# A change to a kernel

A Trainium2 kernel in raw Bass. Each change is traced through the code before it is run; then its result is given, and at the end why.

## The inputs

From the reference program:

~~~python
D_MODEL = 1024
BATCH = 1
SEQ = 256
DEPTH = 1
RET_WIDTH = D_MODEL
RET_HEADS = 8
RET_HEAD_DIM = RET_WIDTH // RET_HEADS
RET_CHUNK = 128
ROPE_BASE = 10000.0
LRU_WIDTH = D_MODEL
LRU_BLOCKS = 8
LRU_BLOCK_DIM = LRU_WIDTH // LRU_BLOCKS
LRU_C = 8.0
CONV_WIDTH = 4
MIX_WIDTH = RET_WIDTH + LRU_WIDTH
IN_SPLITS = (RET_WIDTH, 2 * RET_WIDTH, 3 * RET_WIDTH, 4 * RET_WIDTH, 4 * RET_WIDTH + LRU_WIDTH)
IN_WIDTH = 4 * RET_WIDTH + 2 * LRU_WIDTH
NORM_EPS = 1e-6
DEPTH_2 = 2
CTX_LEN = 256
GRID_W = 64
N_BRANCH = 3
BRANCH_W = D_MODEL // 2
HEAD_DIM = 64
ML_HEADS = 4
ML_HEAD_DIM = BRANCH_W // ML_HEADS
ML_CHUNK = 64
GQA_HEADS = BRANCH_W // HEAD_DIM
GQA_KV_HEADS = 2
GQA_GROUP = GQA_HEADS // GQA_KV_HEADS
NA_HEADS = BRANCH_W // HEAD_DIM
NA_WIN_R = 8
NA_WIN_C = 16
Q_BLOCK = 128
ROPE_THETA = 10000.0
FFN_DIM = ((8 * D_MODEL // 3 + 127) // 128) * 128
CONV_K = 3
EPS = 1e-6
IN_SPLITS_2 = tuple(sum(IN_SIZES[:i + 1]) for i in range(len(IN_SIZES) - 1))
def setup_inputs(seed=0):
    out = dict(first_inputs(seed))
    for name, value in second_inputs(seed + 1).items():
        if name != "x":
            out[name + "_2"] = value
    return out
def setup_inputs(seed=0):
    import zlib
    import numpy as np
    out = dict(_drawn_inputs(seed))
    spreads = {}
    factors = {'conv_b': 2.829,
     'gate_a_b': 34.225,
     'gate_x_b': 23.445,
     'g_post_ffn_2': 2.762,
     'g_ml_out_2': 3.097,
     'g_q_2': 8.0,
     'g_k_2': 8.0,
     'na_rpb_2': 25.557,
     'conv_b_2': 5.458}
    for name, (base, spread) in spreads.items():
        noise = np.random.default_rng([zlib.crc32(name.encode()), seed]).standard_normal(out[name].shape)
        drawn = base * np.exp(spread * noise) if base else spread * noise
        out[name] = jnp.asarray(drawn.astype(out[name].dtype))
    for name, factor in factors.items():
        out[name] = (out[name] * factor).astype(out[name].dtype)
    return out
~~~

## The kernel

This version passes the check below. Parts that the changes do not touch are left out, as marked.

~~~python
from contextlib import ExitStack
import numpy as np
import concourse.bass as bass
from concourse import mybir
F32 = mybir.dt.float32
F32R = mybir.dt.float32r
ACT = mybir.ActivationFunctionType
ALU = mybir.AluOpType
AX = mybir.AxisListType
P = 128
D = 1024
KD = D // P
T = 256
NT = T // P
TT = 2 * T
COLS = 512
KP = 2
RING = 4
# ... lines 19 to 25 stand in the diff
MH = 4
AH = 8
HD = 64
BW = 512
FF = 2816
FB = FF // P
# ... lines 32 to 66 left out
def stream():
    out = chunk("w_in", 0, 0, 12)
    for first, end in ((KD, 2 * KD), (0, KD // 2), (KD // 2, KD)):
        for c in range(2):
            out += [("w_out", 0, c, k) for k in range(first, end, KP)]
    for l in range(LAYERS):
        out += chunk("w_in_2", l, 0, 9)
        for b in range(3):
            for half in range(2):
                out += chunk("w_in_2", l, 9 + 2 * b + half, 10 + 2 * b + half)
                out += chunk("w_branch", l, 2 * b + half, 2 * b + half + 1, BW // P)
        out += chunk("w_out_2", l, 0, 2)
        out += chunk("w_up", l, 0, FB // 2)
        out += chunk("w_down", l, 0, 2, FB)
    return out
# ... lines 82 to 95 stand in the diff
    es = ExitStack()
    base = (nc.sbuf_base + 31) // 32 * 32
    KB = 1024
    def sb(name, shape, at, dt=F32):
# ... lines 100 to 103 left out
    w_raw = sb("w_raw", [P, RING, KP * COLS], 48 * KB)
    w_hi = sb("w_hi", [P, RING, KP, COLS], 64 * KB, F32R)
    w_lo = sb("w_lo", [P, RING, KP, COLS], 80 * KB, F32R)
    R = 96 * KB
# ... lines 108 to 130 left out
    S = R
# ... lines 132 to 134 left out
    aq = sb("aq", [P, 2 * NT, BW], S)
# ... lines 136 to 145 left out
    gkT = sb("gkT", [P, 2, TT], R + 64.0625 * KB)
# ... lines 147 to 157 left out
    at = [C]
# ... lines 159 to 182 left out
    junk_mix = sb("junk_mix", [P, 4, COLS], R + 48.0625 * KB)
    junk_ffn = sb("junk_ffn", [P, 4, COLS], 32 * KB)
# ... lines 185 to 191 left out
    bank = [es.enter_context(nc.psum_tensor(f"bank{b}", [P, 512], F32)) for b in range(8)]
    bank_filled = [es.enter_context(nc.semaphore(f"bank_filled{b}")) for b in range(8)]
# ... lines 194 to 200 stand in the diff
    rot_loaded = es.enter_context(nc.semaphore("rot_loaded"))
    gatew_loaded = es.enter_context(nc.semaphore("gatew_loaded"))
    decay_loaded = es.enter_context(nc.semaphore("decay_loaded"))
    rowg_loaded = es.enter_context(nc.semaphore("rowg_loaded"))
    x_loaded = [es.enter_context(nc.semaphore(f"x_loaded{t}")) for t in range(NT)]
    ctx_loaded = es.enter_context(nc.semaphore("ctx_loaded"))
    gout_loaded = es.enter_context(nc.semaphore("gout_loaded"))
    bias_loaded = [es.enter_context(nc.semaphore(f"bias_loaded{s}")) for s in range(4)]
    out_stored = es.enter_context(nc.semaphore("out_stored"))
    c_loaded = es.enter_context(nc.semaphore("c_loaded"))
    mod_loaded = [es.enter_context(nc.semaphore(f"mod_loaded{s}")) for s in range(MOD_SLOTS)]
    mod_used = es.enter_context(nc.semaphore("mod_used"))
    class Counter:
        def __init__(self, name):
            self.name, self.sem, self.n = name, es.enter_context(nc.semaphore(name)), 0
# ... lines 216 to 302 left out
    pieces = [0]
    def take(pe, key, pool="rot"):
# ... lines 305 to 311 left out
    def filled(key):
# ... lines 313 to 337 left out
    class Steps:
# ... lines 339 to 353 left out
        def mark(self, counter, key):
            plan[(counter.name, key)] = self.at
    A, W = Steps("act_chain"), Steps("dve_chain")
    with nc.Block() as block:
        @block.sync
        def _(sp):
            sp.dma_start(tab[:], tab_in).then_inc(tab_loaded, 16)
            sp.dma_start(vec[:], vec_in).then_inc(vec_loaded, 16)
            after = mod_after()
            m = 0
# ... lines 364 to 370 stand in the diff
                    sp.dma_start(c_rows[:], c_in).then_inc(c_loaded, 16)
                if p == 2 * RING - 1:
                    sp.dma_start(gatew[:], gatew_in).then_inc(gatew_loaded, 16)
                if p == 4 * RING - 1:
                    sp.dma_start(decay[:], decay_in).then_inc(decay_loaded, 16)
                    sp.dma_start(rowg[:], rowg_in).then_inc(rowg_loaded, 16)
                while m < len(after) and after[m] <= p:
                    if m >= MOD_SLOTS:
                        sp.wait_ge(mod_used, m - MOD_SLOTS + 1)
                    sp.dma_start(mod_w[:, m % MOD_SLOTS, :], mods_in[m]).then_inc(mod_loaded[m % MOD_SLOTS], 16)
                    m += 1
        @block.gpsimd
        def _(pool):
            def split_lo(i, s, first):
# ... lines 385 to 396 stand in the diff
                for s in range(RING):
                    split_lo(i, s, False)
        @block.tensor
        def _(pe):
            def gemm(banks, tiles, x_hi, x_lo, weights_stationary, beside=None, inputs=None,
# ... lines 402 to 404 left out
                n = tiles // KP
                at = pieces[0]
                order = [([p], banks) for p in range(n - RING if by_bank else n)]
                if by_bank:
                    order += [(range(n - RING, n), [bank_]) for bank_ in banks]
                for some, of in order:
                    for p in some:
                        s = (at + p) % RING
# ... lines 413 to 419 stand in the diff
                            if key not in held:
                                held[key] = take(pe, key, pool) if opens else psum(key)
                            for i, (oc, wc, xcols) in enumerate(subs):
                                for kk in range(KP):
                                    k = p * KP + kk
                                    for t, (w, x) in enumerate(((w_hi, x_hi), (w_hi, x_lo), (w_lo, x_hi))):
# ... lines 426 to 430 left out
                            if key == banks[-1][0]:
# ... lines 432 to 434 left out
                            elif p == n - 1 and closes:
                                mm.then_inc(*filled(key))
# ... lines 437 to 447 left out
            def gemm_tok(key, tts, x_hi, x_lo, tiles=KD, cols=COLS, at=0, **more):
                per = 512 // cols
                banks = []
# ... lines 451 to 457 left out
            for g in range(KD // 2):
# ... lines 459 to 463 left out
                mm.then_inc(*filled(("xT", g)))
            xs = slice(0, T)
            def gate(n):
# ... lines 467 to 471 left out
                mm.then_inc(*filled(("gate", n)))
            def ret_scores(h):
# ... lines 474 to 478 left out
                mm.then_inc(*filled(("rs", h)))
            def ret_out(h):
# ... lines 481 to 486 left out
                mm.then_inc(*filled(("ro", h)))
            def ret_turn(h):
# ... lines 489 to 492 left out
                mm.then_inc(*filled(("ry", h)))
# ... lines 494 to 523 left out
            def out_last():
                at = pieces[0]
                for t in range(NT):
                    for c in range(2):
                        key = (("out", c), t)
                        for p in range(2):
                            n = at + 2 * c + p
# ... lines 531 to 537 stand in the diff
                                for i, (w, x) in enumerate(((w_hi, mix_hi), (w_hi, mix_lo), (w_lo, mix_hi))):
                                    mm = pe.matmul(psum(key)[:], x[:, k, t * P:(t + 1) * P], w[:, n % RING, kk, :],
# ... lines 540 to 542 left out
                        if t == NT - 1:
                            plan[("filled", key)] = ("piece", 0, at + 2 * (c + 1), at + 2 * (c + 1))
                        else:
                            mm.then_inc(*filled(key))
                            b, count = plan[("filled", key)][1:3]
                            plan[("filled", key)] = ("bank", b, count, at + 1)
# ... lines 549 to 567 left out
            for c in range(2):
                gemm_tok(("out", c), [0, 1], mix_hi, mix_lo, tiles=4, opens=False, closes=False,
                         inputs=None if c else lambda p: drained_at(("ry", KP * p + KP - 1)))
            out_last()
            def norm_T(l, which, tts):
                for t in tts:
                    pe.wait_ge(*xn_ready.at((l, which, t)))
                for k in range(KD):
# ... lines 576 to 578 left out
                    mm.then_inc(*filled(("nT", l, which, k)))
            def normed(l, which):
                return lambda p: hT_ready.at((l, which, KP * p + KP - 1))
            def spread(l, which, sets):
                pe.wait_ge(*gcol_ready.at((l, which)))
                for s in sets:
                    for half in range(2):
# ... lines 586 to 590 left out
                        mm.then_inc(*filled(("spread", l, which, s, half)))
            for l in range(LAYERS):
                last = l == LAYERS - 1
                every = slice(0, TT)
                tts = list(range(4))
                q_tts = [2, 3] if last else tts
# ... lines 597 to 599 left out
                def turn_heads():
                    for t in q_tts:
                        pe.wait_ge(*aq_ready.at((l, t)))
                    for j in range(4):
# ... lines 604 to 606 left out
                        mm.then_inc(*filled(("gqT", l, j)))
                    for t in tts:
                        pe.wait_ge(*ak_ready.at((l, t)))
                    for j in range(2):
# ... lines 611 to 613 left out
                        mm.then_inc(*filled(("gkT", l, j)))
                def attention(kind, q_, k_, v_, prob):
                    pe.wait_ge(*drained_at((("nv", l), 3) if kind == "na" else ("gkT", l, 1)))
# ... lines 617 to 619 left out
                    def a_scores(u):
# ... lines 621 to 626 left out
                        mm.then_inc(*filled((kind, "s", l, h, t)))
                    def a_turn(u):
# ... lines 629 to 633 left out
                        mm.then_inc(*filled((kind, "t", l, h, t)))
                    def a_out(u):
# ... lines 636 to 646 left out
                        if h % 2 == 1 and t == q_tts[-1]:
                            mm.then_inc(*filled((kind, "o", l, h // 2)))
# ... lines 649 to 659 left out
                banks = [((("kv", l), g), [(slice(j * T, (j + 1) * T), slice(0, T),
                                           slice((2 * g + j) * P, (2 * g + j + 1) * P)) for j in range(2)])
                         for g in range(2)]
                outs = [(key, take(pe, key), subs, False) for key, subs in banks]
                gkey = ("gates", l)
                outs.append((gkey, take(pe, gkey), [(every, slice(T, T + P), every)], True))
# ... lines 666 to 672 stand in the diff
                        for n, (oc, wc, xcols) in enumerate(subs):
                            for kk in range(KP):
                                k = p * KP + kk
                                for t, (w, x) in enumerate(((w_hi, hT_hi), (w_hi, hT_lo), (w_lo, hT_hi))):
# ... lines 677 to 680 left out
                        if p == KD // KP - 1 and key != gkey:
                            mm.then_inc(*filled(key))
                    mm.then_inc(piece_used, 1)
                    if p == KD // KP - 1:
# ... lines 685 to 704 left out
                mm.then_inc(*filled(("acol", l)))
                pe.wait_ge(*drained_at((("mv", l), 3)))
                pe.wait_ge(*drained_at(("acol", l)))
                def ml_rows(h):
                    for d in range(2):
# ... lines 710 to 714 left out
                        mm.then_inc(*filled(("mb", l, h, d)))
                def ml_scores(h, s):
# ... lines 717 to 719 left out
                    mm.then_inc(*filled(("ms", l, h, s)))
                def ml_out(h, d):
                    pe.wait_ge(*ml_w_ready.at((l, h)))
                    for g in range(len(q_tts) // 2):
# ... lines 724 to 730 left out
                        mm.then_inc(*filled(("mh", l, h, d, g)))
# ... lines 732 to 755 left out
                        gemm_T(("br", l, b, half), qs, yT_hi, yT_lo, tiles=BW // P, beside=beside)
                def turn_mlstm():
                    pe.wait_ge(*ml_y.at(l))
                    for h in range(MH):
# ... lines 760 to 762 left out
                        mm.then_inc(*filled(("my", l, h)))
# ... lines 764 to 783 left out
        def _(act):
            a = nc.scalar
            def split_hi(upto):
                while hi_done[0] < min(upto, NPIECES):
                    p = hi_done[0]
                    act.wait_ge(raw_loaded[p % RING], 16 * (p // RING + 1))
                    if p >= RING:
                        act.wait_ge(piece_used, p - RING + 1)
                    a.activation(w_hi[:, p % RING].rearrange("p k n -> p (k n)"), w_raw[:, p % RING, :],
                                 ACT.Copy).then_inc(hi_ready, 1)
                    hi_done[0] += 1
            def ahead(key):
                split_hi(plan.get(("filled", key), (0, 0, 0, 0))[3] + RING - 1)
# ... lines 797 to 846 left out
            def tok(c, dst, func):
                half = slice(0, COLS) if c < 6 else slice(COLS, D)
                for g in range(2):
# ... lines 850 to 852 left out
                    a.activation(dst[:, g, half], psum(key)[:], func).then_inc(*A.drain(key))
# ... lines 854 to 857 left out
            def ret_mix(h):
                ahead(("ry", h))
                act.wait_ge(*filled_at(("ry", h)))
                a.activation(mix_hi[:, h, :], psum(("ry", h))[:, 0:T], ACT.Copy).then_inc(*A.tell(ret_hi, h))
# ... lines 862 to 934 left out
            def output(l, which, w, tts, o, junk, gains, nxt):
                for c in range(2):
                    for g, t in enumerate(tts):
# ... lines 938 to 940 left out
                        if c == 0:
                            if which == "mix" and g == 0:
                                act.wait_ge(*merged_ready.at((l, KD - 1)))
                            a.activation(o[:, t, 0:COLS], psum(key)[:], ACT.Copy).then_inc(*A.next())
# ... lines 945 to 956 left out
                    if c == 0:
                        if which == "ffn":
                            act.wait_ge(*fT_ready.at((l, FB // 2 - 1)))
# ... lines 960 to 967 left out
            for l in range(LAYERS):
                last = l == LAYERS - 1
                tts = list(range(4))
                q_tts = [2, 3] if last else tts
                t0 = q_tts[0] * P
                nq = TT - t0
# ... lines 974 to 1069 left out
                for g, t in enumerate(q_tts):
# ... lines 1071 to 1073 left out
                    a.activation(aq[:, t, :], psum(key)[:], ACT.Copy).then_inc(*A.drain(key))
# ... lines 1075 to 1084 left out
                for j in range(2):
# ... lines 1086 to 1088 left out
                    a.activation(gkT[:, j, :], psum(key)[:], ACT.Copy).then_inc(*A.drain(key))
# ... lines 1090 to 1097 left out
                a.activation(zo[:, q_tts[0]:, :], zo[:, q_tts[0]:, :], ACT.Sigmoid).then_inc(*A.tell(zo_ready, l))
# ... lines 1099 to 1128 left out
                def merge(b, beside=None):
                    per = 512 // nq
                    for half in range(2):
                        def gate(g, key):
# ... lines 1133 to 1143 left out
                        if half == 1 and b < 2:
# ... lines 1145 to 1147 left out
                            act.wait_ge(*filled_at((("br", l, b, 1), 4 // per - 1)))
# ... lines 1149 to 1163 left out
                for c in range(FB // 2 + lag):
                    if c < FB // 2:
                        for g in range(4 // per):
# ... lines 1167 to 1171 left out
                            for j in range(per):
                                q = g * per + j
                                blk = 2 * c + q % 2 + (FB if q >= 2 else 0)
                                a.activation(conv[:, q, conv_cols(c)], psum(key)[:, j * nq:(j + 1) * nq], ACT.Identity,
                                             scale=V(f"ffn_w{l}", 2 * FB + blk), bias=V(f"ffn_b{l}", blk))\
# ... lines 1177 to 1185 left out
                output(l, "ffn", "down", q_tts, o_ffn, junk_ffn, gain_ffn, None if last else (l + 1, "mix"))
            act.wait_ge(out_stored, 32)
# ... lines 1188 to 1193 stand in the diff
            dve.wait_ge(*root_ready.at("b1"))
# ... lines 1195 to 1199 left out
            for g in range(KD // 2):
                dve.wait_ge(*xT_hi_ready.at(g))
                v.tensor_tensor(xT_lo[:, 2 * g:2 * g + 2, :], xt_tmp[:, 2 * g:2 * g + 2, :],
                                xT_hi[:, 2 * g:2 * g + 2, :].bitcast(F32), ALU.subtract).then_inc(*W.tell(xT_ready, g))
# ... lines 1204 to 1206 left out
            v.tensor_tensor(lam[:, 2, :], lam[:, 2, :], lam[:, 3, :], ALU.add).then_inc(*W.next())
# ... lines 1208 to 1217 stand in the diff
                    for s in range(sets):
# ... lines 1219 to 1225 left out
            def mod_ops(n):
                for _ in range(n):
                    next(mods, None)
            def mod_bias(l, j0, j1, sets, done):
                dve.wait_ge(mod_used, done)
# ... lines 1231 to 1236 stand in the diff
                for half in (slice(0, HD), slice(HD, P)):
                    src = slice(HD, P) if half.start == 0 else slice(0, HD)
                    v.tensor_tensor(rot_tmp[half, :, :], ps[src, :, :], rot[src, 1, :].unsqueeze(1).to_broadcast([HD, 2, T]), ALU.mult)\
# ... lines 1240 to 1242 left out
                dve.wait_ge(*W.last())
# ... lines 1244 to 1249 stand in the diff
                for j in range(1, 4):
                    dve.wait_ge(*W.last())
                    v.scalar_tensor_tensor(xc[:, n, :], xlT[:, n, j:j + T], V("conv_w", 8 * j + n), xc[:, n, :],
# ... lines 1253 to 1266 stand in the diff
                    v.bn_stats(bnst[:, t, 0:6], ps[:, t * P:(t + 1) * P]).then_inc(*W.next())
# ... lines 1268 to 1271 left out
            def ret_norm(h):
# ... lines 1273 to 1277 left out
                dve.wait_ge(*ret_root.at(h))
# ... lines 1279 to 1284 stand in the diff
                                    bnst[:, 2 + h % 2, 2 + t:3 + t], ALU.subtract, ALU.mult)\
                        .then_inc(*(W.drain(key) if t == NT - 1 else W.next()))
            def ret_gate(h):
                dve.wait_ge(*W.last())
# ... lines 1289 to 1294 stand in the diff
            def rotated(c, dst, ready, i):
# ... lines 1296 to 1304 stand in the diff
                dve.wait_ge(*lru_hi.at(n))
                v.tensor_tensor(mix_lo[:, HEADS + n, :], xc[:, n, :], mix_hi[:, HEADS + n, :].bitcast(F32), ALU.subtract)\
                    .then_inc(*W.tell(lru_y, n))
            dve.wait_ge(*c_ready.at(0))
            mod_ops(4)
            for n in range(4):
                conv_block(n)
            mod_ops(2)
            for n in range(4, HEADS):
                conv_block(n)
            mod_ops(2)
# ... lines 1316 to 1325 left out
            mod_ops(2)
# ... lines 1327 to 1335 left out
            mod_ops(2)
# ... lines 1337 to 1342 stand in the diff
            ret_norm(1)
# ... lines 1344 to 1361 left out
            mod_ops(4)
            rotated(8, qT, q_ready, 2)
            mod_ops(4)
            rotated(9, kT, k_ready, 2)
            mod_ops(2)
            ret_decay(4)
            mod_ops(2)
            ret_decay(5)
            ret_norm(4)
# ... lines 1371 to 1376 stand in the diff
            ret_decay(7)
# ... lines 1378 to 1385 left out
            mod_ops(2)
            mod_bias(0, 0, 16, 2, 16)
# ... lines 1388 to 1393 stand in the diff
                W.mark(h1_ready, t)
# ... lines 1395 to 1423 left out
            def norm(l, which, tts):
                o = 0 if which == "mix" else 3
# ... lines 1426 to 1431 stand in the diff
                    parts = [(1, T, TT)] if t0 else [(0, 0, T), (1, T, TT)]
# ... lines 1433 to 1440 left out
            def norm_lo(l, which, k, t0):
                dve.wait_ge(*hT_hi_ready.at((l, which, k)))
# ... lines 1443 to 1457 stand in the diff
                    v.tensor_tensor(o[:, t, COLS:D], psum(key)[:], gains[:, t // 2, COLS:D], ALU.mult).then_inc(*W.drain(key))
# ... lines 1459 to 1467 left out
            for l in range(LAYERS):
                last = l == LAYERS - 1
                tts = list(range(4))
                q_tts = [2, 3] if last else tts
                t0 = q_tts[0] * P
                nq = TT - t0
# ... lines 1474 to 1476 left out
                if l == 0:
                    norm_gains(0, "mix")
                    for t in tts:
                        norm_tile(0, "mix", t)
                norm(l, "mix", tts)
                sq = gprob[:, 0, :]
# ... lines 1483 to 1488 stand in the diff
                    dve.wait_ge(*W.last())
# ... lines 1490 to 1539 left out
                def attention(kind, prob):
                    units = [(h, t) for h in range(AH) for t in q_tts]
# ... lines 1542 to 1546 left out
                    def maxes(u):
                        h, t = units[u]
# ... lines 1549 to 1554 stand in the diff
                                load_bias(h)
                                dve.wait_ge(*W.last())
# ... lines 1557 to 1589 left out
                def gate_rows():
# ... lines 1591 to 1608 left out
                    v.tensor_tensor(rows[0:G, 0, :], rows[0:G, 0, :], rows[0:G, 3, :], ALU.subtract).then_inc(*W.next())
# ... lines 1610 to 1621 left out
                    v.scalar_tensor_tensor(rows[0:G, 3, :], rows[0:G, 3, :], -1.0, rows[0:G, 4, :], ALU.mult, ALU.subtract)\
# ... lines 1623 to 1627 left out
                for _ in attention("ga", gprob):
                    next(rows_steps, None)
# ... lines 1630 to 1646 stand in the diff
                    for u0, u1 in ml_ranges(d, s, t0 // P):
                        if u0 <= s * P < u1:
# ... lines 1649 to 1657 left out
                        ins.then_inc(*(W.drain(key) if fin and s == 3 else W.next()))
                    W.mark(ml_e, (l, h, d, s))
# ... lines 1660 to 1665 stand in the diff
                            dve.wait_ge(*ml_exp.at((l, h, d, s)))
                            w_ = ml_w[:, d, s, u0:u1]
                            v.tensor_tensor(w_, psum(key)[:, u0:u1], w_, ALU.mult)\
                                .then_inc(*(W.drain(key) if n == len(parts) - 1 else W.next()))
                    W.mark(ml_w_ready, (l, h))
# ... lines 1671 to 1676 stand in the diff
                        v.tensor_copy(rs[:, 48:50], ps[:, :, P]).then_inc(*W.next())
# ... lines 1678 to 1721 left out
                for t in q_tts:
# ... lines 1723 to 1725 left out
                                               ALU.mult, ALU.mult).then_inc(*W.next())
# ... lines 1727 to 1732 stand in the diff
                W.mark(yT_ready, (l, 0))
                def merge(b, beside=None):
                    per = 512 // nq
                    banks = 4 // per
                    for half in range(2):
                        for n in range(KD // KP * banks):
                            if beside:
                                beside.slot()
                            if l == 0 and (b == 2 or n % 2):
                                mod_ops(1)
                        for p in range(BW // P // KP):
                            for g in range(banks):
                                if p == BW // P // KP - 1:
                                    branch(b, half, g, per)
                                if beside:
                                    beside.slot()
                        if b == 2:
                            W.mark(merged_sum, (l, half))
# ... lines 1751 to 1756 stand in the diff
                                            ALU.subtract).then_inc(*W.next())
# ... lines 1758 to 1764 stand in the diff
                    m = merged[:, 4 * half + g * per:4 * half + (g + 1) * per, t0:TT]
                    if b == 0:
                        v.tensor_tensor(m, ps, gate, ALU.mult).then_inc(*W.drain(key))
                        W.mark(gate_used, (l, b, half, g))
                    else:
                        v.tensor_tensor(gate, ps, gate, ALU.mult).then_inc(*W.drain(key))
                        dve.wait_ge(*W.last())
                        v.tensor_tensor(m, m, gate, ALU.add).then_inc(*W.tell(gate_used, (l, b, half, g)))
                na = Beside(attention("na", nprob), NA_EVERY, NA_SKIP if last else 2 * NA_SKIP)
                merge(0, na)
# ... lines 1775 to 1780 stand in the diff
                if l == 0:
                    mod_bias(0, 16, 48, 2, 48)
                    post_gains(0, "mix")
                post(l, "mix", "wo", q_tts, o_mix, gain_mix, (l, "ffn"))
                norm(l, "ffn", q_tts)
                per = 512 // nq
# ... lines 1787 to 1794 stand in the diff
                                dve.wait_ge(*W.last())
                            for j in range(per):
                                q = g * per + j
                                blk = 2 * c + q % 2 + (FB if q >= 2 else 0)
                                ps = psum(key)[:, j * nq:(j + 1) * nq].rearrange("p (s t) -> p s t", t=T)
                                cv = conv[:, q, conv_cols(c)].rearrange("p (s t) -> p s t", t=T)
                                src, dst = (ps[:, :, 0:T - 1], cv[:, :, 1:T]) if tap == 0 else (ps[:, :, 1:T], cv[:, :, 0:T - 1])
                                v.scalar_tensor_tensor(dst, src, V(f"ffn_w{l}", tap * 2 * FB + blk), dst, ALU.mult, ALU.add)\
# ... lines 1803 to 1805 left out
                    if done >= 0:
# ... lines 1807 to 1810 left out
                        v.tensor_tensor(fT_lo[:, 2 * done:2 * done + 2, t0:TT], a_,
# ... lines 1812 to 1820 stand in the diff
    w = np.asarray(w)
    cols = np.asarray(cols)
    block = np.where(cols >= 0, w[:, np.maximum(cols, 0)], np.zeros((), w.dtype))
    return block.reshape(-1, KP, P, COLS).transpose(0, 2, 1, 3).reshape(-1, P, KP * COLS)
def chunk_columns(name, c):
    r = np.arange
    if name == "w_in":
        first = [8, 9, 0, 2, 4, 6, 10, 11, 1, 3, 5, 7][c]
        return r(first * COLS, (first + 1) * COLS)
    if name == "w_in_2":
        mq, mk, mv, mo, mg = 0, BW, 2 * BW, 3 * BW, 4 * BW
        aq = mg + 16
        ak, av = aq + BW, aq + BW + P
        nq = av + P
        zg = nq + 3 * BW
# ... lines 1836 to 1883 left out
def shape_tables():
# ... lines 1885 to 1893 left out
    half = HD // 2
# ... lines 1895 to 1919 left out
def kernel(**inputs):
# ... lines 1921 to 1951 left out
    plan = {}
# ... lines 1953 to 1957 left out
~~~

## The check

Each version is built for the chip and then run in the instruction-level simulator with its race detector on. The run must end, and the outputs must be finite and agree with the reference within bounds. A version can fail by a data race, a semaphore race, a deadlock, NaN or inf, wrong values, a read of memory that it has not written, or a refusal by the build. The simulator fills memory that was never written with NaN and refuses most reads of bytes that still belong to an earlier tile.

## Change 1, to the kernel above

~~~diff
--- before.py
+++ after.py
@@ -19,7 +19,6 @@
 RET_EVERY, RET_SKIP, GA_EVERY, ML_EVERY, NA_EVERY, NA_SKIP = 4, 2, 1, 1, 2, 8
 MOD_BLOCKS = 6 * D // P
 MOD_SLOTS = 2
-LO_PARTS = 4
 BOTH_MODS = 2 * KD
 EPS = 1e-6
 HEADS = 8
@@ -82,14 +81,16 @@
 NPIECES = len(stream())
 FIRST_MERGE = stream().index(("w_in_2", 0, 9, 0))
 LAST_OUT = stream().index(("w_out", 0, 0, KD // 2))
+FIRST_DOWN = stream().index(("w_down", 0, 0, 0))
 FIRST_UP = stream().index(("w_up", 0, 0, 0))
 def mod_after():
     at = [3, 3, 8, 10, 12, 15, 20, 21, 23, 26, 28, 36, 37, 41, 42, 46]
     for half in range(6):
         first = FIRST_MERGE + 6 * half
         at += [first + 4 + i for i in range(4)] if half < 4 else [first + 3 + i // 2 for i in range(8)]
-    for n in range(4 * (FB // 2)):
-        at += [FIRST_UP + 3 + n] * (1 + (n >= 28 and n % 4 == 0))
+    for c in range(FB // 2):
+        at += [FIRST_UP + 4 * c + 5 + i for i in range(2 if c < 8 else 4)]
+    at += [FIRST_DOWN + 4 + 4 * k // 5 for k in range(20)]
     return at
 def build(nc, wst, mods_in, c_in, x_in, ctx_in, vec_in, tab_in, rot_in, decay_in, gatew_in, rowg_in, gout_in, bias_in, out, plan,
           planning):
@@ -194,7 +195,8 @@
     bank_drained = [es.enter_context(nc.semaphore(f"bank_drained{b}")) for b in range(8)]
     raw_loaded = [es.enter_context(nc.semaphore(f"raw_loaded{s}")) for s in range(RING)]
     hi_ready = es.enter_context(nc.semaphore("hi_ready"))
-    lo_ready = es.enter_context(nc.semaphore("lo_ready"))
+    lo0_ready = es.enter_context(nc.semaphore("lo0_ready"))
+    lo1_ready = es.enter_context(nc.semaphore("lo1_ready"))
     piece_used = es.enter_context(nc.semaphore("piece_used"))
     tab_loaded = es.enter_context(nc.semaphore("tab_loaded"))
     vec_loaded = es.enter_context(nc.semaphore("vec_loaded"))
@@ -364,7 +366,8 @@
             for p in range(NPIECES):
                 s = p % RING
                 if p >= RING:
-                    sp.wait_ge(lo_ready, LO_PARTS * (p - RING + 1))
+                    sp.wait_ge(lo0_ready, p - RING + 1)
+                    sp.wait_ge(lo1_ready, p - RING + 1)
                 sp.dma_start(w_raw[:, s, :], wst[p]).then_inc(raw_loaded[s], 16)
                 if p == RING - 1:
                     sp.dma_start(rot[:], rot_in).then_inc(rot_loaded, 16)
@@ -385,12 +388,8 @@
                 pool.wait_ge(hi_ready, i * RING + s + 1)
                 if not first:
                     pool.wait_ge(piece_used, (i - 1) * RING + s + 1)
-                for q in range(LO_PARTS):
-                    n = KP * COLS // LO_PARTS
-                    part = slice(q * n, (q + 1) * n)
-                    nc.gpsimd.tensor_tensor(w_lo[:, s].rearrange("p k n -> p (k n)")[:, part], w_raw[:, s, part],
-                                            w_hi[:, s].rearrange("p k n -> p (k n)")[:, part].bitcast(F32),
-                                            ALU.subtract).then_inc(lo_ready, 1)
+                nc.gpsimd.tensor_tensor(w_lo[:, s, 0, :], w_raw[:, s, 0:COLS], w_hi[:, s, 0, :].bitcast(F32),
+                                        ALU.subtract).then_inc(lo0_ready, 1)
             for s in range(RING):
                 split_lo(0, s, True)
             with pool.Fori(1, NPIECES // RING) as i:
@@ -413,7 +412,8 @@
                         pieces[0] = at + p + 1
                         if of[0][0] == banks[0][0]:
                             pe.wait_ge(hi_ready, at + p + 1)
-                            pe.wait_ge(lo_ready, LO_PARTS * (at + p + 1))
+                            pe.wait_ge(lo0_ready, at + p + 1)
+                            pe.wait_ge(lo1_ready, at + p + 1)
                             if inputs is not None:
                                 pe.wait_ge(*inputs(p))
                         for key, subs in of:
@@ -531,7 +531,8 @@
                             pieces[0] = max(pieces[0], n + 1)
                             if t == 0:
                                 pe.wait_ge(hi_ready, n + 1)
-                                pe.wait_ge(lo_ready, LO_PARTS * (n + 1))
+                                pe.wait_ge(lo0_ready, n + 1)
+                                pe.wait_ge(lo1_ready, n + 1)
                                 pe.wait_ge(*drained_at(("ry", 5 + KP * p)))
                             for kk in range(KP):
                                 k = 4 + KP * p + kk
@@ -666,7 +667,8 @@
                 for p in range(KD // KP):
                     s = pieces[0] % RING
                     pe.wait_ge(hi_ready, pieces[0] + 1)
-                    pe.wait_ge(lo_ready, LO_PARTS * (pieces[0] + 1))
+                    pe.wait_ge(lo0_ready, pieces[0] + 1)
+                    pe.wait_ge(lo1_ready, pieces[0] + 1)
                     pieces[0] += 1
                     pe.wait_ge(*normed(l, "mix")(p))
                     for key, ps, subs, stationary in outs:
@@ -1188,6 +1190,16 @@
         @block.vector
         def _(dve):
             v = nc.vector
+            lo_done = [0]
+            def split_lo(upto):
+                while lo_done[0] < min(upto, NPIECES):
+                    p = lo_done[0]
+                    dve.wait_ge(hi_ready, p + 1)
+                    v.tensor_tensor(w_lo[:, p % RING, 1, :], w_raw[:, p % RING, COLS:KP * COLS],
+                                    w_hi[:, p % RING, 1, :].bitcast(F32), ALU.subtract).then_inc(lo1_ready, 1)
+                    lo_done[0] += 1
+            def ahead(key):
+                split_lo(plan.get(("filled", key), (0, 0, 0, 0))[3] + RING - 1)
             v.memset(zero[:], 0.0).then_inc(*W.next())
             v.memset(eps[:], EPS).then_inc(*W.tell(eps_ready, 0))
             v.memset(xlT[:, :, 0:3], 0.0).then_inc(*W.next())
@@ -1208,10 +1220,12 @@
             dve.wait_ge(*W.last())
             v.tensor_scalar(lam[:, 0, :], lam[:, 2, :], -8.0, None, ALU.mult).then_inc(*W.next())
             v.tensor_scalar(lam[:, 1, :], lam[:, 2, :], -16.0, None, ALU.mult).then_inc(*W.tell(lam_scaled, 0))
+            after = mod_after()
             def modulations():
                 for m in range(LAYERS * MOD_BLOCKS):
                     l, j = divmod(m, MOD_BLOCKS)
                     sets = 2 if l == 0 or j < BOTH_MODS else 1
+                    split_lo(after[m] - 1)
                     dve.wait_ge(mod_loaded[m % MOD_SLOTS], 16 * (m // MOD_SLOTS + 1))
                     if m:
                         dve.wait_ge(mod_used, m)
@@ -1231,6 +1245,7 @@
                 b = V(f"b_mod{l}", j0, j1 - j0).unsqueeze(2).to_broadcast([P, j1 - j0, sets])
                 v.tensor_tensor(modT[:, l, j0:j1, 0:sets], modT[:, l, j0:j1, 0:sets], b, ALU.add).then_inc(*W.next())
             def rotate(key, dst, b, rotated, tk):
+                ahead(key)
                 dve.wait_ge(*filled_at(key))
                 dve.wait_ge(rot_loaded, 16)
                 ps = psum(key)[:].rearrange("p (b t) -> p b t", b=2)
@@ -1244,6 +1259,7 @@
                 v.tensor_tensor(dst[:, b:b + 2, :], dst[:, b:b + 2, :], rot_tmp[:], ALU.add).then_inc(*W.tell(rotated, tk))
                 dve.wait_ge(*W.last())
             def conv_block(n):
+                ahead((("in", n // 4), n % 4 // 2))
                 dve.wait_ge(*drained_at((("in", n // 4), n % 4 // 2)))
                 v.tensor_scalar(xc[:, n, :], xlT[:, n, 0:T], V("conv_w", n), V("conv_b", n), ALU.mult, ALU.add)\
                     .then_inc(*W.next())
@@ -1253,14 +1269,17 @@
                                            ALU.mult, ALU.add).then_inc(*(W.tell(conv_ready, n) if j == 3 else W.next()))
             def ret_decay(h):
                 key = ("rs", h)
+                ahead(key)
                 dve.wait_ge(*filled_at(key))
                 ps = psum(key)
                 if h >= 2:
+                    ahead(("ro", h - 2))
                     dve.wait_ge(*filled_at(("ro", h - 2)))
                 v.tensor_tensor(sT[:, h % 2, 0:T], ps[:, 0:T], decay[:, h, :], ALU.mult).then_inc(*W.next())
                 v.tensor_tensor(sT[:, h % 2, T:T + P], ps[:, T:T + P], decay[:, h, 0:P], ALU.mult).then_inc(*W.drain(key))
             def ret_stats(h):
                 key = ("ro", h)
+                ahead(key)
                 dve.wait_ge(*filled_at(key))
                 ps = psum(key)
                 for t in range(NT):
@@ -1279,6 +1298,7 @@
                 v.reciprocal(bnst[:, 2 + h % 2, 2:4], bnst[:, h % 2, 6:8]).then_inc(*W.next())
                 dve.wait_ge(*W.last())
                 if h >= 2:
+                    ahead(("ry", h - 2))
                     dve.wait_ge(*filled_at(("ry", h - 2)))
                 for t in range(NT):
                     v.tensor_scalar(onrm[:, h % 2, t * P:(t + 1) * P], ps[:, t * P:(t + 1) * P], mu[:, t:t + 1],
@@ -1289,6 +1309,7 @@
                 o = onrm[:, h % 2, :].rearrange("p (t c) -> p t c", t=NT)
                 v.tensor_tensor(o, o, sg[:, :, h * P:(h + 1) * P], ALU.mult).then_inc(*W.tell(ret_y, h))
             def ret_lo(h):
+                ahead(("ry", h))
                 dve.wait_ge(*ret_hi.at(h))
                 v.tensor_tensor(mix_lo[:, h, :], psum(("ry", h))[:, 0:T], mix_hi[:, h, :].bitcast(F32), ALU.subtract)\
                     .then_inc(*W.drain(("ry", h)))
@@ -1296,9 +1317,11 @@
                 for g in range(2):
                     rotate((("in", c), g), dst, 2 * (i + g), ready, i + g)
             def lru_input(n):
+                ahead(("gate", n))
                 dve.wait_ge(*drained_at(("gate", n)))
                 v.tensor_tensor(lru_i[:, n, :], lru_i[:, n, :], xc[:, n, :], ALU.mult).then_inc(*W.tell(lru_ix, n))
             def lru_gating(n):
+                ahead((("in", 6 + n // 4), n % 4 // 2))
                 dve.wait_ge(*drained_at((("in", 6 + n // 4), n % 4 // 2)))
                 v.tensor_tensor(xc[:, n, :], xc[:, n, :], glT[:, n, :], ALU.mult).then_inc(*W.tell(lru_gated, n))
             def lru_lo(n):
@@ -1337,6 +1360,7 @@
             ret_decay(1)
             ret_norm(0)
             for g in range(2):
+                ahead((("in", 5), g))
                 dve.wait_ge(*drained_at((("in", 5), g)))
             ret_gate(0)
             ret_decay(2)
@@ -1371,6 +1395,7 @@
             ret_decay(6)
             ret_norm(5)
             for g in range(2):
+                ahead((("in", 11), g))
                 dve.wait_ge(*drained_at((("in", 11), g)))
             ret_gate(4)
             ret_gate(5)
@@ -1388,6 +1413,7 @@
             for t in range(NT):
                 for c in range(2):
                     key = (("out", c), t)
+                    ahead(key)
                     dve.wait_ge(*filled_at(key))
                     r = resid[1][:, t, c * COLS:(c + 1) * COLS]
                     v.tensor_tensor(r, psum(key)[:], r, ALU.add).then_inc(*W.drain(key))
@@ -1426,6 +1452,7 @@
                 t0 = tts[0] * P
                 for k in range(KD):
                     key = ("nT", l, which, k)
+                    ahead(key)
                     dve.wait_ge(*filled_at(key))
                     if k >= 4:
                         dve.wait_ge(*hT_hi_ready.at((l, which, k - 4)))
@@ -1443,15 +1470,21 @@
                 v.tensor_tensor(hT_lo[:, k, t0:TT], ptmp[:, k % 4, t0:TT], hT_hi[:, k, t0:TT].bitcast(F32), ALU.subtract)\
                     .then_inc(*W.tell(hT_ready, (l, which, k)))
             def post(l, which, w, tts, o, gains, nxt):
+                ahead(("spread", l, which, tts[-1] // 2, 1))
                 dve.wait_ge(*gain_ready.at((l, which)))
                 if nxt is not None:
                     norm_gains(*nxt)
                     post_gains(*nxt)
                 for g, t in enumerate(tts):
+                    ahead(((w, l, 0), g))
                     dve.wait_ge(*drained_at(((w, l, 0), g)))
                     v.tensor_tensor(o[:, t, 0:COLS], o[:, t, 0:COLS], gains[:, t // 2, 0:COLS], ALU.mult).then_inc(*W.next())
+                if l == 0 and which == "ffn":
+                    mod_ops(10)
+                    mod_bias(1, 24, MOD_BLOCKS, 1, 96)
                 for g, t in enumerate(tts):
                     key = ((w, l, 1), g)
+                    ahead(key)
                     dve.wait_ge(*stat_ready.at((l, which, t)))
                     v.tensor_tensor(ss[:, 24 + t:25 + t], ss[:, 8 + 2 * t:9 + 2 * t], ss[:, 9 + 2 * t:10 + 2 * t], ALU.add)\
                         .then_inc(*W.tell(post_ms, (l, which, t)))
@@ -1483,6 +1516,7 @@
                 if last:
                     v.memset(ss[:, 8:24], 1.0).then_inc(*W.next())
                 for g, t in enumerate(q_tts):
+                    ahead((("aq", l), g))
                     dve.wait_ge(*drained_at((("aq", l), g)))
                     dve.wait_ge(*W.last())
                     v.tensor_tensor(sq, aq[:, t, :], aq[:, t, :], ALU.mult).then_inc(*W.next())
@@ -1549,6 +1583,7 @@
                         nk = TT if t >= 2 else T
                         key = (kind, "s", l, h, t)
                         ps = psum(key)
+                        ahead(key)
                         dve.wait_ge(*filled_at(key))
                         if kind == "na" and t >= 2:
                             if h >= 4 and t == 2:
@@ -1630,17 +1665,21 @@
                 for _ in rows_steps:
                     pass
                 key = ("acol", l)
+                ahead(key)
                 dve.wait_ge(*filled_at(key))
                 v.tensor_copy(acol[:].rearrange("p t j g -> p (t j g)"), psum(key)[:, 0:8 * G]).then_inc(*W.drain(key))
                 W.mark(acol_ready, l)
                 v.memset(mv[:, :, :, P:P + 1], 1.0).then_inc(*W.next())
                 dve.wait_ge(*floor_ready.at(l))
+                ahead(("gkT", l, 1))
                 dve.wait_ge(*drained_at(("gkT", l, 1)))
                 def ml_exponents(h, d, s):
                     mask = tab[:, TAT["causal"]:TAT["causal"] + P] if d == 0 else tab[:, TAT["anticausal"]:TAT["anticausal"] + P]
                     key = ("mb", l, h, d)
+                    ahead(key)
                     dve.wait_ge(*filled_at(key))
                     if h:
+                        ahead(("mh", l, h - 1, d, len(q_tts) // 2 - 1))
                         dve.wait_ge(*filled_at(("mh", l, h - 1, d, len(q_tts) // 2 - 1)))
                     ac = acol[:, s, 0, 32 * d + h:32 * d + h + 1]
                     ops = []
@@ -1660,6 +1699,7 @@
                 def ml_weights(h):
                     for s in range(4):
                         key = ("ms", l, h, s)
+                        ahead(key)
                         dve.wait_ge(*filled_at(key))
                         parts = [(d, u0, u1) for d in range(2) for u0, u1 in ml_ranges(d, s, t0 // P)]
                         for n, (d, u0, u1) in enumerate(parts):
@@ -1671,6 +1711,7 @@
                 def ml_norm(h, d):
                     for g in range(len(q_tts) // 2):
                         key = ("mh", l, h, d, g)
+                        ahead(key)
                         dve.wait_ge(*filled_at(key))
                         ps = psum(key)[:, 0:2 * (P + 1)].rearrange("p (t e) -> p t e", t=2)
                         ta = q_tts[2 * g]
@@ -1727,6 +1768,7 @@
                 W.mark(ml_y, l)
                 for h in range(MH):
                     key = ("my", l, h)
+                    ahead(key)
                     dve.wait_ge(*yT_hi_ready.at((l, 0, h)))
                     v.scalar_tensor_tensor(yT_lo[:, h, t0:TT], psum(key)[:, t0:TT], V(f"g_ml{l}", h),
                                            yT_hi[:, h, t0:TT].bitcast(F32), ALU.mult, ALU.subtract).then_inc(*W.drain(key))
@@ -1751,6 +1793,7 @@
                     if b < 2:
                         if b == 1:
                             beside.finish()
+                        ahead((("br", l, b, 1), banks - 1))
                         for j in range(4):
                             dve.wait_ge(*yT_hi_ready.at((l, b + 1, j)))
                             v.tensor_tensor(yT_lo[:, j, t0:TT], (gqT, nqT)[b][:, j, t0:TT], yT_hi[:, j, t0:TT].bitcast(F32),
@@ -1758,7 +1801,9 @@
                         W.mark(yT_ready, (l, b + 1))
                 def branch(b, half, g, per):
                     key = (("br", l, b, half), g)
+                    ahead(key)
                     dve.wait_ge(*filled_at(key))
+                    ahead((("zg", l, b, half), g))
                     dve.wait_ge(*drained_at((("zg", l, b, half), g)))
                     gate = ptmp[:, g * per:(g + 1) * per, t0:TT]
                     ps = psum(key)[:].rearrange("p (b t) -> p b t", b=per)
@@ -1775,6 +1820,7 @@
                 merge(1, na)
                 merge(2)
                 for k in range(KD):
+                    ahead((("br", l, 2, 1), 4 // (512 // nq) - 1))
                     dve.wait_ge(*merged_hi.at((l, k)))
                     v.tensor_tensor(hT_lo[:, k, t0:TT], merged[:, k, t0:TT], hT_hi[:, k, t0:TT].bitcast(F32), ALU.subtract)\
                         .then_inc(*W.tell(merged_ready, (l, k)))
@@ -1787,8 +1833,9 @@
                 for c in range(FB // 2 + lag):
                     for g in range(4 // per if c < FB // 2 else 0):
                         key = (("up", l, c), g)
+                        ahead(key)
                         if not last:
-                            mod_ops(2 if c < 4 or (c > 6 and g == 0) else 1)
+                            mod_ops(1)
                         dve.wait_ge(*conv_mid.at((l, c, g)))
                         for tap in (0, 2):
                             if tap == 2:
@@ -1812,9 +1859,9 @@
                                         fT_hi[:, 2 * done:2 * done + 2, t0:TT].bitcast(F32), ALU.subtract)\
                             .then_inc(*W.tell(fT_ready, (l, done)))
                 if not last:
-                    mod_ops(2 * MOD_BLOCKS)
-                    mod_bias(1, 0, BOTH_MODS, 2, 96)
-                    mod_bias(1, BOTH_MODS, MOD_BLOCKS, 1, 96)
+                    mod_ops(10)
+                    mod_bias(1, 0, BOTH_MODS, 2, 64)
+                    mod_bias(1, BOTH_MODS, 24, 1, 72)
                 post(l, "ffn", "down", q_tts, o_ffn, gain_ffn, None if last else (l + 1, "mix"))
     es.close()
 def pieces_of(w, cols):
~~~

### Trace

1. Hunks in order.
- `LO_PARTS` goes.
- `FIRST_DOWN` appears, and the tail of `mod_after` is rewritten.
- `lo_ready` becomes `lo0_ready` and `lo1_ready`.
- SP waits for both at `p - RING + 1`.
- GpSimd writes only `w_lo[:, s, 0, :]`, with one increment.
- PE waits for both counts in `gemm`, `out_last` and the kv/gates loop.
- Vector gains `split_lo`, writing `w_lo[:, p % RING, 1, :]`, and `ahead`.
- Mod operations call `split_lo(after[m] - 1)`.
- `ahead` calls are added before many waits.
- `post` gains `mod_ops(10)` and `mod_bias(1, 24, ...)`.
- The up loop uses `mod_ops(1)`, and the tail uses `mod_ops(10)` with biases at counts 64 and 72.

2. Do the halves cover the piece? A slot is [128, 2, 512]. GpSimd takes raw columns 0:512 into k=0; Vector takes 512:1024 into k=1. `w_hi` is viewed as `p (k n)`, so k=1 is exactly columns 512 to 1023. All operands are SBUF and start at partition 0; the inputs are fp32, `w_hi` through bitcast. The quadrant hang that the Trainium skill (VectorE) describes needs two SBUF inputs in different quadrants; here they share one.

3. Are the counts right? Each piece adds one to `lo0_ready` by GpSimd and one to `lo1_ready` by Vector. PE at piece n waits for n+1 on both. Each semaphore has one incrementing engine in queue order, so no other increment can meet the wait.

4. Can Vector overwrite `w_lo` while PE reads piece p-4? Vector itself waits only for `hi_ready, p + 1`. ACT waits for `piece_used, p - RING + 1` before the activation that raises `hi_ready`. For p=4 that is piece_used 1, so piece 0 is used. PE used it, ACT waited, Vector waits on ACT: the order is transitive and complete.

5. Is `w_raw` safe for reload? SP for p=4 waits lo0>=1 and lo1>=1. Both subtractions follow hi_ready>=1, so ACT's read of slot 0 is finished too.

6. Does `mod_after` still have 96 entries? 16 + 4*4 + 2*8 = 48. The up part gives 8*2 + 3*4 = 28, the down part 20. The total is 96.

7. Question: `mod_ops(1)` runs 4 times for each of 11 chunks in layer 0, 44 steps, yet only 28 blocks are scheduled there. The old call `mod_ops(2 * MOD_BLOCKS)` and `for s in range(sets)` indicate one step per set. Blocks j<16 take 2 steps (32), so 44 steps cover 16+12 = 28 blocks. Two `mod_ops(10)` calls cover the other 20. The old up loop gave 32+12+20 = 64 steps, also 32+32. The counts agree.

8. Bias counts: blocks 0..15 of layer 1 need mod_used 64, blocks 16..23 need 72, blocks 24..47 need 96. By the first biases 28+10 = 38 blocks are issued, mod_used reaching 86. By the last all 48 are. `sets` is 2 below `BOTH_MODS` and 1 above; the bias calls match. Do gains read blocks too early? `post(0, "ffn")` calls `norm_gains(1, "mix")` and `post_gains(1, "mix")`. Layer 0 biases 0..15 before its mix norm gains, and 16 on before its post gains; six groups of 8 put the mix group in 0..23. The bodies are left out, but the ffn gains come only in `post(1, "mix")`, after the last bias.

9. Deadlock in the up loop? At chunk c, `ahead` splits up to FU+4c+7 at most, needing hi of piece 4c+6, hence PE use of piece 4c+2, which belongs to chunk c. ACT reaches the same key to produce `conv_mid`. For c<8 the mod blocks come after pieces 4c+5 and 4c+6, each needing the block two back, used at chunk c-1. For c=8..10 they come after 4c+5 to 4c+8. The third waits for this chunk's first, which Vector consumes at g=0 before needing it; raw piece 4c+8 needs lo counts 4c+5, already done. No cycle.

10. Deadlock in down? The first ten blocks are 76..85, the last after FD+11. Vector splits through FD+9, needing PE use of FD+5. All `fT_ready` are issued by then, so PE can run. Block 87 after FD+12 waits for mod_used 86, met by those ten. Then piece FD+13 loads, and block 88 waits for block 86. Vector's `ahead((("down", 0, 0), g))` needs at most piece FD+13, loaded before SP parks on block 88. Then `mod_ops(10)` frees it: after FD+13..+19 Vector splits through FD+17, needing PE use of FD+13. PE is then in column chunk 1; whether its banks are free depends on drains of the chunk 0 keys, which ACT performs, and of earlier `up` keys, which Vector performs. No wait on Vector's second loop shows in the printed lines.

11. `out_last`: the plan for t=0 is at+1 for c=0 and at+3 for c=1. Vector first splits to at+4, which is exactly what PE needs for pieces at..at+3. Actually `at` there is `pieces[0]` at the start of `out_last`, and `max(...)` keeps the piece count. For t=1, c=0 the bound is at+5; piece at+4 needs piece at used, done in that same t=1 pass. It closes for PE; ACT's matching calls are left out.

12. Startup: PE piece 0 now needs Vector, whose first split is in `mod_ops(4)` after `c_ready`. `c_in` is loaded at p=RING-1=3, with no lo wait, so SP gets there. Block 0 calls `split_lo(2)` and is loaded after piece 3. `c_ready` must come from ACT before ACT asks for hi of piece 4; ACT's lines there are left out. Then `conv_block(0)` takes lo to 7, and block 2 (after 8) asks for 7: covered. Block 3 (after 10) asks for 9 against 11 from the `("in", 1)` keys.

13. The softer point: Vector's `ahead` asks for hi two pieces beyond what its key needs. If ACT sat waiting on Vector's result for that key with a smaller bound of its own, a cycle would form. For drained keys (`in`, `gate`, `zg`, `aq`) ACT has already called on the same key. For `("ry", h)` its `ahead` is printed. For `rs`, `ro`, and the `na` scores ACT's lines are left out, so this stays unproven either way.

14. Tail: at the end both sides cap at NPIECES; the last down keys drive `split_lo` to NPIECES. Moving mod operations into the down phase keeps `mod_w` alive later; its placement is left out, though the old schedule already loaded up to FU+46, inside down.

15. Weighing: coverage, counts, block totals and the traced up and down waits all close. The riskiest new access is Vector's write of `w_lo[:, p % RING, 1, :]`, closed by ACT's `act.wait_ge(piece_used, p - RING + 1)` before `hi_ready`. The remaining danger is a cycle through unseen ACT waits. The forecast is a pass, with deadlock as the main alternative.

Verdict before the run: it passes the check (chance of passing: 70 in 100).

### Result

The version passed the check. It also gave the right result on a Trainium2 chip.

## Why change 1 passed

A near version deadlocked:

~~~text
DeadlockException: Deadlock detected!
simulate(): machine quiescent with 30 timeline(s) still parked — deadlock:
  core 0 I-13917: parked on SemWait { wait: SyncWait { sync_type: semaphore, id: 118, ant_name: Some("raw_loaded2"), wait_mode: sem_ge_imm, wait_value: Some(608), wait_reg: None }, receive_overhead_ns: 4 }
  core 0 I-1427: parked on SemWait { wait: SyncWait { sync_type: semaphore, id: 120, ant_name: Some("hi_ready"), wait_mode: sem_ge_reg, wait_value: None, wait_reg: Some("Pool_tmp_1423") }, receive_overhead_ns: 8 }
[cut]
~~~

From that version to this one:

~~~diff
--- before.py
+++ after.py
@@ -82,4 +82,5 @@
 FIRST_MERGE = stream().index(("w_in_2", 0, 9, 0))
 LAST_OUT = stream().index(("w_out", 0, 0, KD // 2))
+FIRST_DOWN = stream().index(("w_down", 0, 0, 0))
 FIRST_UP = stream().index(("w_up", 0, 0, 0))
 def mod_after():
@@ -88,6 +89,7 @@
         first = FIRST_MERGE + 6 * half
         at += [first + 4 + i for i in range(4)] if half < 4 else [first + 3 + i // 2 for i in range(8)]
-    for n in range(4 * (FB // 2)):
-        at += [FIRST_UP + 3 + n] * (1 + (n >= 28 and n % 4 == 0))
+    for c in range(FB // 2):
+        at += [FIRST_UP + 4 * c + 5 + i for i in range(2 if c < 8 else 4)]
+    at += [FIRST_DOWN + 4 + 4 * k // 5 for k in range(20)]
     return at
 def build(nc, wst, mods_in, c_in, x_in, ctx_in, vec_in, tab_in, rot_in, decay_in, gatew_in, rowg_in, gout_in, bias_in, out, plan,
@@ -1478,4 +1480,7 @@
                     dve.wait_ge(*drained_at(((w, l, 0), g)))
                     v.tensor_tensor(o[:, t, 0:COLS], o[:, t, 0:COLS], gains[:, t // 2, 0:COLS], ALU.mult).then_inc(*W.next())
+                if l == 0 and which == "ffn":
+                    mod_ops(10)
+                    mod_bias(1, 24, MOD_BLOCKS, 1, 96)
                 for g, t in enumerate(tts):
                     key = ((w, l, 1), g)
@@ -1831,5 +1836,5 @@
                         ahead(key)
                         if not last:
-                            mod_ops(2 if c < 4 or (c > 6 and g == 0) else 1)
+                            mod_ops(1)
                         dve.wait_ge(*conv_mid.at((l, c, g)))
                         for tap in (0, 2):
@@ -1855,7 +1860,7 @@
                             .then_inc(*W.tell(fT_ready, (l, done)))
                 if not last:
-                    mod_ops(2 * MOD_BLOCKS)
-                    mod_bias(1, 0, BOTH_MODS, 2, 96)
-                    mod_bias(1, BOTH_MODS, MOD_BLOCKS, 1, 96)
+                    mod_ops(10)
+                    mod_bias(1, 0, BOTH_MODS, 2, 64)
+                    mod_bias(1, BOTH_MODS, 24, 1, 72)
                 post(l, "ffn", "down", q_tts, o_ffn, gain_ffn, None if last else (l + 1, "mix"))
     es.close()
~~~

The weak place is the ring between the weight loads, the modulation loads and Vector's new `ahead(key)`.

`raw_loaded2` at 608 gives 16 * (p // 4 + 1) with slot 2, so p = 150. The stream puts FIRST_UP at 144, so this is FIRST_UP + 6. The first up key ends at FIRST_UP + 4, and `+ RING - 1` makes `ahead` split through FIRST_UP + 6.

In the near version blocks 48, 49 and 50 followed pieces FIRST_UP + 3, + 4 and + 5. Block 50 waits for `mod_used` 49, so block 48 must be used. Vector reaches block 48 only in the `mod_ops` after `ahead(key)`. Piece 150 waits for block 50, and Vector waits for piece 150. That Vector and SP are the other parked parties is likely, since the cut message prints neither. The old kernel had no such wait in front: in each pass of the up loop Vector ran `mod_ops` first and only then waited for `conv_mid`.

`at += [FIRST_UP + 4 * c + 5 + i for i in range(2 if c < 8 else 4)]` keeps it right. Before piece 4c + 6 only that chunk's first block is queued, and it needs only a block used before that chunk began. `mod_ops(1)` uses exactly 2 or 4 blocks per chunk. The other 20 follow down pieces FIRST_DOWN + 4 to + 19, and Vector uses ten before `post` and ten between its two loops. The rule comes from the code's waits.

The trace in hindsight. The forecast was right. Step 9 decided it: it traced the up-loop ring where the near version stopped. Step 10 did the same for down.

Step 11, "at+3 for c=1": false. `("bank", b, count, at + 1)` uses one fixed `at`, so both c give at+1. The split to at+4 stands.

Step 13, "two pieces beyond what its key needs": false. It is three: the first up key needs pieces through FIRST_UP + 3 and the split runs through FIRST_UP + 6, the piece 150 of the message.

Step 15 names the `w_lo` write as riskiest, while the near run failed in the modulation loads.

Steps 7 and 8 (bodies), 12 and 13 (ACT's waits) and 14 rested on left-out lines. The run settles that no cycle arises there.

To carry over. When an engine takes over part of a run-ahead weight split, list which loads one DMA queue issues before the farthest piece it now waits for, and check that none needs work that engine does after that wait.
